# Pre-fill of the spare expert-output rows in DRAM, with additional semaphore waits across the SP, Pool, ACT and DVE streams

A Trainium2 kernel in raw Bass, reviewed for correctness before it was run.

## The reference

~~~python
import jax, jax.numpy as jnp
from jax import lax
import numpy as np
D_MODEL = 1024
BATCH = 1
SEQ = 1024
DEPTH = 1
ATT_HEADS = 8
ATT_HEAD_DIM = 64
ATT_WIDTH = ATT_HEADS * ATT_HEAD_DIM
Q_BLOCK = 128
CONV_WIDTH = 512
CONV_TAPS = 31
SC_WIDTH = 512
SC_TAPS = 3
N_BRANCH = 3
_IN_SIZES = (ATT_WIDTH, ATT_WIDTH, ATT_WIDTH, ATT_HEADS,
             CONV_WIDTH, CONV_WIDTH, SC_WIDTH, SC_WIDTH, SC_WIDTH)
IN_COLS = sum(_IN_SIZES)
IN_SPLITS = [sum(_IN_SIZES[:i + 1]) for i in range(len(_IN_SIZES) - 1)]
N_EXPERTS = 32
N_GROUPS = 8
EXPERTS_PER_GROUP = N_EXPERTS // N_GROUPS
TOP_K = 2
EXPERT_FF = 512
DISPATCH_BLOCK = 256
DEEPNORM_ALPHA = (2 * DEPTH) ** 0.25
DEEPNORM_BETA = (8 * DEPTH) ** -0.25
LN_EPS = 1e-5
kernel_name = "fox_conformer_shortconv_grouped_moe_deepnorm"
def layer_norm(x, g, b):
    xf = x.astype(jnp.float32)
    mu = jnp.mean(xf, axis=-1, keepdims=True)
    xc = xf - mu
    var = jnp.mean(xc * xc, axis=-1, keepdims=True)
    y = xc * lax.rsqrt(var + LN_EPS) * g.astype(jnp.float32) + b.astype(jnp.float32)
    return y.astype(x.dtype)
def causal_depthwise_conv(x, w):
    taps, chans = w.shape
    return lax.conv_general_dilated(
        x, w[:, None, :].astype(x.dtype), window_strides=(1,),
        padding=((taps - 1, 0),), dimension_numbers=("NWC", "WIO", "NWC"),
        feature_group_count=chans)
def fox_attention(q, k, v, f_logit):
    B, S, H, Dh = q.shape
    scale = Dh ** -0.5
    c = jnp.cumsum(jax.nn.log_sigmoid(f_logit.astype(jnp.float32)), axis=1)
    c = jnp.transpose(c, (0, 2, 1))
    q = jnp.transpose(q, (0, 2, 1, 3))
    k = jnp.transpose(k, (0, 2, 1, 3))
    v = jnp.transpose(v, (0, 2, 1, 3))
    outs = []
    for i in range(S // Q_BLOCK):
        lo, hi = i * Q_BLOCK, (i + 1) * Q_BLOCK
        qb = q[:, :, lo:hi]
        kb = k[:, :, :hi]
        vb = v[:, :, :hi]
        s = jnp.einsum("bhqd,bhkd->bhqk", qb, kb).astype(jnp.float32) * scale
        s = s + c[:, :, lo:hi, None] - c[:, :, None, :hi]
        mask = (lo + jnp.arange(Q_BLOCK))[:, None] >= jnp.arange(hi)[None, :]
        s = jnp.where(mask, s, -jnp.inf)
        p = jax.nn.softmax(s, axis=-1).astype(vb.dtype)
        outs.append(jnp.einsum("bhqk,bhkd->bhqd", p, vb))
    o = jnp.concatenate(outs, axis=2)
    return jnp.transpose(o, (0, 2, 1, 3)).reshape(B, S, H * Dh)
def hybrid_mixer(x, w_in, b_forget, conv_w, conv_b, conv_ln_g, conv_ln_b, sc_w,
                 w_branch, w_gate, b_gate, w_out):
    B, S, _ = x.shape
    z = x @ w_in
    q, k, v, f, glu_a, glu_g, sc_b, sc_c, sc_h = jnp.split(z, IN_SPLITS, axis=-1)
    shp = (B, S, ATT_HEADS, ATT_HEAD_DIM)
    br_att = fox_attention(q.reshape(shp), k.reshape(shp), v.reshape(shp), f + b_forget)
    u = glu_a * jax.nn.sigmoid(glu_g)
    u = causal_depthwise_conv(u, conv_w) + conv_b
    br_conv = jax.nn.silu(layer_norm(u, conv_ln_g, conv_ln_b))
    br_sc = sc_b * causal_depthwise_conv(sc_c * sc_h, sc_w)
    merged = None
    for n, br in enumerate((br_att, br_conv, br_sc)):
        gate = jax.nn.sigmoid(x @ w_gate[n] + b_gate[n])
        term = gate * (br @ w_branch[n])
        merged = term if merged is None else merged + term
    return merged @ w_out
def grouped_moe(x, w_router, b_router, w_up, w_down):
    B, S, D = x.shape
    T = B * S
    M = DISPATCH_BLOCK
    xt = x.reshape(T, D)
    logits = (xt @ w_router).astype(jnp.float32) + b_router.astype(jnp.float32)
    probs = jax.nn.softmax(logits, axis=-1).reshape(T, N_GROUPS, EXPERTS_PER_GROUP)
    vals, idx = lax.top_k(probs, TOP_K)
    best = jnp.argmax(vals.sum(-1), axis=-1)
    sel_vals = jnp.take_along_axis(vals, best[:, None, None], axis=1)[:, 0]
    sel_idx = jnp.take_along_axis(idx, best[:, None, None], axis=1)[:, 0] \
        + best[:, None] * EXPERTS_PER_GROUP
    gates = sel_vals / jnp.sum(sel_vals, axis=-1, keepdims=True)
    A = T * TOP_K
    e_flat = sel_idx.reshape(A).astype(jnp.int32)
    g_flat = gates.reshape(A)
    tok_flat = jnp.arange(A, dtype=jnp.int32) // TOP_K
    order = jnp.argsort(e_flat)
    e_sorted = e_flat[order]
    counts = jnp.bincount(e_flat, length=N_EXPERTS).astype(jnp.int32)
    padded = (counts + M - 1) // M * M
    pad_end = jnp.cumsum(padded)
    pad_start = pad_end - padded
    start = jnp.cumsum(counts) - counts
    dest = pad_start[e_sorted] + jnp.arange(A, dtype=jnp.int32) - start[e_sorted]
    n_blocks = (A + N_EXPERTS * (M - 1) + M - 1) // M
    P = n_blocks * M
    slot_tok = jnp.full((P,), T, jnp.int32).at[dest].set(tok_flat[order])
    slot_gate = jnp.zeros((P,), jnp.float32).at[dest].set(g_flat[order])
    block_expert = jnp.minimum(
        jnp.searchsorted(pad_end, jnp.arange(n_blocks, dtype=jnp.int32) * M, side="right"),
        N_EXPERTS - 1)
    x_pad = jnp.concatenate([xt, jnp.zeros((1, D), xt.dtype)], axis=0)
    xs = x_pad[slot_tok].reshape(n_blocks, M, D)
    def expert_block(args):
        xb, e = args
        a, g = jnp.split(xb @ w_up[e], 2, axis=-1)
        return (jax.nn.silu(g) * a) @ w_down[e]
    ys = lax.map(expert_block, (xs, block_expert)).reshape(P, D)
    out = jax.ops.segment_sum(ys * slot_gate[:, None].astype(ys.dtype), slot_tok,
                              num_segments=T + 1)[:T]
    return out.reshape(B, S, D)
def setup_inputs(seed: int = 0) -> dict:
    key = jax.random.key(seed)
    ks = jax.random.split(key, 24)
    f32 = jnp.float32
    L, D = DEPTH, D_MODEL
    nrm = lambda k, shape: jax.random.normal(k, shape, f32)
    x = nrm(ks[0], (BATCH, SEQ, D))
    w_in = nrm(ks[1], (L, D, IN_COLS)) * D ** -0.5
    b_forget = 3.0 + 0.1 * nrm(ks[2], (L, ATT_HEADS))
    conv_w = nrm(ks[3], (L, CONV_TAPS, CONV_WIDTH)) * CONV_TAPS ** -0.5
    conv_b = 0.02 * nrm(ks[4], (L, CONV_WIDTH))
    conv_ln_g = 1.0 + 0.02 * nrm(ks[5], (L, CONV_WIDTH))
    conv_ln_b = 0.02 * nrm(ks[6], (L, CONV_WIDTH))
    sc_w = nrm(ks[7], (L, SC_TAPS, SC_WIDTH)) * SC_TAPS ** -0.5
    w_branch = nrm(ks[8], (L, N_BRANCH, ATT_WIDTH, D)) * (ATT_WIDTH ** -0.5 * DEEPNORM_BETA)
    w_gate = nrm(ks[9], (L, N_BRANCH, D, D)) * D ** -0.5
    b_gate = 0.02 * nrm(ks[10], (L, N_BRANCH, D))
    w_out = nrm(ks[11], (L, D, D)) * (D ** -0.5 * DEEPNORM_BETA)
    ln1_g = 1.0 + 0.02 * nrm(ks[12], (L, D))
    ln1_b = 0.02 * nrm(ks[13], (L, D))
    w_up = nrm(ks[14], (L, N_EXPERTS, D, 2 * EXPERT_FF)) * D ** -0.5
    w_down = nrm(ks[15], (L, N_EXPERTS, EXPERT_FF, D)) * (EXPERT_FF ** -0.5 * DEEPNORM_BETA)
    ln2_g = 1.0 + 0.02 * nrm(ks[16], (L, D))
    ln2_b = 0.02 * nrm(ks[17], (L, D))
    w_router = nrm(ks[18], (D, N_EXPERTS)) * D ** -0.5
    b_router = 0.01 * nrm(ks[19], (N_EXPERTS,))
    return {"x": x, "w_in": w_in, "b_forget": b_forget, "conv_w": conv_w,
            "conv_b": conv_b, "conv_ln_g": conv_ln_g, "conv_ln_b": conv_ln_b,
            "sc_w": sc_w, "w_branch": w_branch, "w_gate": w_gate, "b_gate": b_gate,
            "w_out": w_out, "ln1_g": ln1_g, "ln1_b": ln1_b, "w_up": w_up,
            "w_down": w_down, "ln2_g": ln2_g, "ln2_b": ln2_b,
            "w_router": w_router, "b_router": b_router}
def reference(x, w_in, b_forget, conv_w, conv_b, conv_ln_g, conv_ln_b, sc_w,
              w_branch, w_gate, b_gate, w_out, ln1_g, ln1_b, w_up, w_down,
              ln2_g, ln2_b, w_router, b_router):
    for l in range(DEPTH):
        h = hybrid_mixer(x, w_in[l], b_forget[l], conv_w[l], conv_b[l], conv_ln_g[l],
                         conv_ln_b[l], sc_w[l], w_branch[l], w_gate[l], b_gate[l], w_out[l])
        x = layer_norm(DEEPNORM_ALPHA * x + h, ln1_g[l], ln1_b[l])
        m = grouped_moe(x, w_router, b_router, w_up[l], w_down[l])
        x = layer_norm(DEEPNORM_ALPHA * x + m, ln2_g[l], ln2_b[l])
    return x
_drawn_inputs = setup_inputs
def setup_inputs(seed=0):
    import zlib
    import numpy as np
    out = dict(_drawn_inputs(seed))
    spreads = {}
    factors = {'b_forget': 34.808,
     'conv_b': 3.859,
     'conv_ln_g': 4.329,
     'conv_ln_b': 7.729,
     'b_gate': 5.446,
     'ln2_g': 8.203,
     'ln2_b': 8.23}
    for name, (base, spread) in spreads.items():
        noise = np.random.default_rng([zlib.crc32(name.encode()), seed]).standard_normal(out[name].shape)
        drawn = base * np.exp(spread * noise) if base else spread * noise
        out[name] = __import__('jax').numpy.asarray(drawn.astype(out[name].dtype))
    for name, factor in factors.items():
        out[name] = (out[name] * factor).astype(out[name].dtype)
    return out
~~~

## The kernel before

This version passed the check below.

Parts that the change does not touch are left out, as marked.

~~~python
import numpy as np
import concourse.bass as bass
from concourse import mybir
from contextlib import ExitStack
FP32 = mybir.dt.float32
FP32R = mybir.dt.float32r
BF16 = mybir.dt.bfloat16
I32 = mybir.dt.int32
ALU = mybir.AluOpType
ACT = mybir.ActivationFunctionType
AX = mybir.AxisListType
P = 128
SEQ = 1024
D = 1024
KT = D // P
TT = SEQ // P
HALF = 512
HEADS, DH = 8, 64
W = 512
CT = W // P
CTAPS, STAPS = 31, 3
NBR = 3
# ... lines 23 to 25 left out
KC = 4
RING = 4
RING5 = 3
ROW_CONVW = 0
ROW_SCW = CTAPS
ROW_CONVB = ROW_SCW + STAPS
ROW_LNG = ROW_CONVB + 1
ROW_LNB = ROW_LNG + 1
ROW_BGATE = ROW_LNB + 1
ROWS = ROW_BGATE + NBR * D // W
NE, NG, EPG, TOPK = 32, 8, 4, 2
FF = 512
NBLK = NE + (SEQ * TOPK) // P
UPT, DNT = D // P, FF // P
XT = UPT + DNT
RRAW, RSPL = 12, 6
ALPHA = 2.0 ** 0.25
EPS = 1e-5
MASKED = -1e30
KB = 1024
PASSES = 3
CONV_LINKS = CTAPS + STAPS
LN_D = 5
KINDS = ("g", "a", "c", "h", "b", "q", "k", "v")
COL = dict(g=G0, a=A0, c=C0, h=H0, b=B0, q=Q0, k=K0, v=V0)
NCH = 2 * len(KINDS)
def program(nc, x, w_in, b_forget, conv_w, conv_b, conv_ln_g, conv_ln_b, sc_w,
# ... lines 53 to 58 left out
    def sem(name):
        return ctx.enter_context(nc.semaphore(name))
    with ctx:
        ctx.enter_context(nc.sbuf_tensor("whole_map", [P, 207 * KB // 4], FP32))
# ... lines 63 to 69 left out
        w_hi = at("w_hi", [P, RING, KC, P], FP32R, 152)
        w_lo = at("w_lo", [P, RING, KC, P], FP32R, 160)
        upad = at("upad", [P, CTAPS - 1 + SEQ], FP32, 168)
        sg = at("sg", [P, SEQ], FP32, 173)
# ... lines 74 to 89 left out
        mask_b = at("mask_b", [P, 2 * P], BF16, 204.75)
        cols = at("cols", [P, ROWS, CT], FP32, 205.25)
        bf = at("bf", [HEADS, 1], FP32, 206)
        stat = at("stat", [P, 2, 16], FP32, 206.125)
# ... lines 94 to 97 left out
        AUG = DH + 2
# ... lines 99 to 107 left out
        merged = at("merged", [P, KT, SEQ], FP32, 80)
        br_hi = at("br_hi", [P, CT, SEQ], FP32R, 168)
        br_lo = at("br_lo", [P, CT, SEQ], FP32R, 184)
        gate_s = at("gate_s", [P, SEQ], FP32, 200)
        wo_raw = at("wo_raw", [P, 4, D], FP32, 64)
# ... lines 113 to 141 left out
        ev = at("ev", [P, 8, NE], FP32, 164)
        biota = at("biota", [P, NBLK], FP32, 165)
        bmap = at("bmap", [P, NBLK, NE], FP32, 166)
        byt = at("byt", [P, 8, TT], FP32, 172.5)
        zeros_i = at("zeros_i", [P, (NBLK + 1) * 2], I32, 173)
        ones_e = at("ones_e", [P, NE], FP32, 174)
        dest_i = at("dest_i", [P, TOPK, TT], I32, 203)
        pairs = at("pairs", [P, TOPK, TT, 2], I32, 203.125)
        expert_i = at("expert_i", [P, NBLK], I32, 203.375)
        last_i = at("last_i", [P, 1], I32, 203.625)
        e_raw = at("e_raw", [P, RRAW, D], FP32, 0)
# ... lines 153 to 161 left out
        ye = at("ye", [P, D], FP32, 116)
        slots = at("slots", [P, NBLK + 1, 2], I32, 120)
        tok_i = at("tok_i", [P, 1], I32, 120.5)
        comb = at("comb", [P, TT, D], FP32, 140)
        zout = at("zout", [P, 2, D], FP32, 124)
        lng2 = at("lng2", [P, D], FP32, 132)
        lnb2 = at("lnb2", [P, D], FP32, 136)
        ps = ctx.enter_context(nc.psum_tensor("ps", [P, 8, HALF], FP32))
        forget_d = nc.dram_tensor("forget_d", [HEADS, 2, 2, SEQ], FP32, kind="Internal").ap()
        x1_d = nc.dram_tensor("x1_d", [SEQ, D], FP32, kind="Internal").ap()
        slot_d = nc.dram_tensor("slot_d", [(NBLK + 1) * P, 2], I32, kind="Internal").ap()
        y_d = nc.dram_tensor("y_d", [NBLK * P, D], FP32, kind="Internal").ap()
        x_in, rows_in, wf_in, forget_out = sem("x_in"), sem("rows_in"), sem("wf_in"), sem("forget_out")
        consts, pads, xt_t, xt_h, xt_l = sem("consts"), sem("pads"), sem("xt_t"), sem("xt_h"), sem("xt_l")
        cols_t, cols_ok, wf_h, wf_l, f_mm, f_act, f_dve = (sem(n) for n in (
            "cols_t", "cols_ok", "wf_h", "wf_l", "f_mm", "f_act", "f_dve"))
        raw_in = [sem(f"raw_in{i}") for i in range(RING)]
        hi_ok = sem("hi_ok")
        lo_ok = sem("lo_ok")
        w_used = sem("w_used")
        evac = [sem("evac0"), sem("evac1")]
        conv_chain = sem("conv_chain")
        ln_stats = sem("ln_stats")
        ln_t, ln_dve, ln_t2, ln_act = sem("ln_t"), sem("ln_dve"), sem("ln_t2"), sem("ln_act")
        qk_in, v_in = sem("qk_in"), sem("v_in")
        qk_h, qk_l = sem("qk_h"), sem("qk_l")
        v_t, v_h, v_l = sem("v_t"), sem("v_h"), sem("v_l")
        s_ok, max_ok, exp_ok, inv_ok, norm_ok = sem("s_ok"), sem("max_ok"), sem("exp_ok"), sem("inv_ok"), sem("norm_ok")
        t_ok, pt_h, pt_l, o_ok, o_out = sem("t_ok"), sem("pt_h"), sem("pt_l"), sem("o_ok"), sem("o_out")
        raw5_in = [sem(f"raw5_in{i}") for i in range(RING5)]
        hi5, lo5, used5 = sem("hi5"), sem("lo5"), sem("used5")
        br_h, br_l, gate_ok, merge_ok, merge_chain = sem("br_h"), sem("br_l"), sem("gate_ok"), sem("merge_ok"), sem("merge_chain")
        wo_in = [sem(f"wo_in{i}") for i in range(4)]
        wo_h, wo_l, par6_in, xres_in = sem("wo_h"), sem("wo_l"), sem("par6_in"), sem("xres_in")
        ms_h, ms_l, y_mm, y1_ok, ln6, z6, g6, x1_ok, x1_out = (sem(n) for n in (
            "ms_h", "ms_l", "y_mm", "y1_ok", "ln6", "z6", "g6", "x1_ok", "x1_out"))
        rt_t1, rt_c, rt_mm, lg_ok = sem("rt_t1"), sem("rt_c"), sem("rt_mm"), sem("lg_ok")
# ... lines 199 to 204 left out
        th_ok, ht_h, ht_l, ye_ok, ye_out = sem("th_ok"), sem("ht_h"), sem("ht_l"), sem("ye_ok"), sem("ye_out")
        par9_in, comb_in, comb_s = sem("par9_in"), sem("comb_in"), sem("comb_s")
        add1 = [sem(f"add1_{t}") for t in range(TT)]
        add2 = [sem(f"add2_{t}") for t in range(TT)]
# ... lines 209 to 215 left out
        def bank3(t):
            return (t + 4) % TT
        def nkeys(r):
            return 2 * (r // 2) + 2
        @block.sync
        def _(sp):
            for t in range(TT):
                sp.dma_start(x_raw[:, t, :], x[0, t * P:(t + 1) * P, :]).then_inc(x_in, 16)
            for lo, hi, src in ((ROW_CONVW, ROW_SCW, conv_w[0]), (ROW_SCW, ROW_CONVB, sc_w[0]), (ROW_CONVB, ROW_LNG, conv_b),
                                (ROW_LNG, ROW_LNB, conv_ln_g), (ROW_LNB, ROW_BGATE, conv_ln_b),
                                (ROW_BGATE, ROWS, b_gate[0].rearrange("n (h w) -> (n h) w", w=W))):
                sp.dma_start(rows[lo:hi, :], src).then_inc(rows_in, 16)
            sp.dma_start(wf_raw[:], w_in[0, :, F0:A0].rearrange("(k p) n -> p k n", p=P),
                         allow_slow_non_contiguous=True).then_inc(wf_in, 16)
            sp.dma_start(bf[:], b_forget.rearrange("a h -> h a"), allow_slow_non_contiguous=True).then_inc(wf_in, 16)
            with nc.sync.Fori(0, CT) as i:
                for c in range(NCH):
                    kind, half = KINDS[c // 2], c % 2
                    sp.wait_ge(lo_ok, i * NCH + c + 1)
                    src = w_in[0, half * KC * P:(half + 1) * KC * P, bass.ds(i * P + COL[kind], P)]
                    sp.dma_start(w_raw[:, c % RING], src.rearrange("(k p) n -> p k n", p=P)).then_inc(raw_in[c % RING], 16)
            sp.wait_ge(ln_act, TT)
            sp.wait_ge(evac[1], 1 + CT * len(KINDS) // 2)
            sp.wait_ge(forget_out, 64)
            with nc.sync.Fori(0, HEADS // 2) as i:
                sp.wait_ge(v_l, i + 1)
                sp.dma_start(vt_raw[:], qkv[:, bass.ds(2 * CT + i, 1), :].rearrange("p a n -> p (a n)")).then_inc(v_in, 16)
                for u in range(2):
                    sp.wait_ge(qk_l, 2 * i + u + 1)
                    for s in range(2):
                        sp.dma_start(qk_raw[0:DH, s, :], qkv[u * DH:(u + 1) * DH, bass.ds(s * CT + i, 1), :].rearrange("p a n -> p (a n)")).then_inc(qk_in, 16)
                    sp.dma_start(qk_raw[DH:AUG, :, :], forget_d[bass.ds(2 * i + u, 1)].rearrange("a s r n -> (a r) s n")).then_inc(qk_in, 16)
            sp.wait_ge(o_out, HEADS * TT // 2 + 1)
            for n in range(NBR):
                with nc.sync.Fori(0, KT) as i:
                    for c in range(RING5):
                        sp.wait_ge(lo5, (n * KT + i) * RING5 + c + 1)
                        if c < 2:
                            src = w_gate[0, n, c * KC * P:(c + 1) * KC * P, bass.ds(i * P, P)]
                        else:
                            src = w_branch[0, n, :, bass.ds(i * P, P)]
                        sp.dma_start(w_raw[:, c], src.rearrange("(k p) n -> p k n", p=P)).then_inc(raw5_in[c], 16)
                if n == 0:
                    sp.wait_ge(br_l, 1)
# ... lines 260 to 268 left out
            sp.dma_start(lnb1[:], ln1_b[0].partition_broadcast(P)).then_inc(par6_in, 16)
            with nc.sync.Fori(0, TT) as t:
                sp.wait_ge(y1_ok, t + 1)
                sp.dma_start(x_res[:], x[0, bass.ds(t * P, P), :]).then_inc(xres_in, 16)
                sp.wait_ge(x1_ok, t + 1)
                sp.dma_start(x1_d[bass.ds(t * P, P), :], x1[:]).then_inc(x1_out, 16)
            def load(n, s0, src):
                sp.wait_ge(e_l, n + 1)
                sp.dma_start(e_raw[:, s0 % RRAW, :], src).then_inc(eraw_in[s0 % RRAW], 16)
            sp.wait_ge(y_mm, TT)
            for s in range(UPT):
# ... lines 280 to 285 left out
            sp.dma_start(comb[:], x1_d.rearrange("(t p) n -> p t n", p=P)).then_inc(comb_in, 16)
            last_b = nc.sync.value_load(last_i[0:1, 0:1], min_val=NE - 1, max_val=NBLK - 1)
            with nc.sync.Fori(1, last_b + 1) as b:
                up_e = nc.sync.value_load(expert_i[0:1, bass.ds(b, 1)], min_val=0, max_val=NE - 1)
                dn_e = nc.sync.value_load(expert_i[0:1, bass.ds(b - 1, 1)], min_val=0, max_val=NE - 1)
                for s in range(XT):
                    n = UPT + (b - 1) * XT + s
                    if s < UPT:
                        src = w_up[0, bass.ds(up_e, 1), s * P:(s + 1) * P, :]
                    else:
                        src = w_down[0, bass.ds(dn_e, 1), (s - UPT) * P:(s - UPT + 1) * P, :]
                    load(n, UPT + s, src.rearrange("a p n -> (a p) n"))
            last_e = nc.sync.value_load(expert_i[0:1, bass.ds(last_b, 1)], min_val=0, max_val=NE - 1)
            for s in range(DNT):
                src = w_down[0, bass.ds(last_e, 1), s * P:(s + 1) * P, :]
                load(UPT + last_b * XT + s, UPT + s, src.rearrange("a p n -> (a p) n"))
            for t in range(TT):
                sp.wait_ge(out_ok, t + 1)
                sp.dma_start(out[0, t * P:(t + 1) * P, :], zout[:, t % 2, :]).then_inc(out_dma[t % 2], 16)
            for u in range(2):
                sp.wait_ge(out_dma[u], 16 * TT // 2)
        @block.gpsimd
        def _(pool):
            nc.gpsimd.memset(ident[:], 0.0).then_inc(consts, 1)
            nc.gpsimd.memset(mask_b[:, 0:P], 0.0).then_inc(consts, 1)
            nc.gpsimd.memset(mask_b[:, P:2 * P], MASKED).then_inc(consts, 1)
            pool.wait_ge(consts, 3)
            nc.gpsimd.affine_select(out=ident[:], in_=ident[:], compare_op=ALU.not_equal, fill=1.0,
                                    base=0, pattern=[[-1, P]], channel_multiplier=1).then_inc(consts, 1)
            nc.gpsimd.affine_select(out=mask_b[:, 0:P], in_=mask_b[:, 0:P], compare_op=ALU.is_ge, fill=MASKED,
                                    base=0, pattern=[[-1, P]], channel_multiplier=1).then_inc(consts, 1)
            pool.wait_ge(consts, 5)
            nc.gpsimd.tensor_copy(ident_b[:], ident[:]).then_inc(consts, 1)
            nc.gpsimd.memset(eps[:], EPS).then_inc(consts, 1)
            nc.gpsimd.memset(upad[:, 0:CTAPS - 1], 0.0).then_inc(pads, 1)
            nc.gpsimd.memset(hpad[:, 0:STAPS - 1], 0.0).then_inc(pads, 1)
            pool.wait_ge(f_dve, 4)
            for side, row, src in ((0, 0, fc), (0, 1, fe), (1, 0, fe), (1, 1, fz)):
                pool.dma_start(forget_d[:, side, row, :], src[:]).then_inc(forget_out, 16)
            with nc.gpsimd.Fori(0, HEADS // 2) as i:
                for g in range(2 * TT):
                    r, n = g % TT, i * 2 * TT + g
                    pool.wait_ge(inv_ok, n + 1)
                    cut = prob[:, g % 2, 0:nkeys(r) * P]
                    nc.gpsimd.tensor_scalar(cut, cut, rinv[:, g % 2:g % 2 + 1], None, ALU.mult).then_inc(norm_ok, 1)
            pool.wait_ge(merge_ok, NBR * KT + 1)
            nc.gpsimd.iota(kneg[:], [[0, TT], [0, NG], [-1, EPG]], base=EPG, channel_multiplier=0,
                           allow_small_or_imprecise_dtypes=True).then_inc(r_const, 1)
            nc.gpsimd.iota(gneg[:], [[0, TT], [-1, NG]], base=NG, channel_multiplier=0,
                           allow_small_or_imprecise_dtypes=True).then_inc(r_const, 1)
            nc.gpsimd.iota(thr[:], [[0, NE], [P, TT - 1]], base=P, channel_multiplier=0,
                           allow_small_or_imprecise_dtypes=True).then_inc(r_const, 1)
            nc.gpsimd.iota(biota[:], [[1, NBLK]], base=0, channel_multiplier=0,
                           allow_small_or_imprecise_dtypes=True).then_inc(r_const, 1)
            for k in range(TOPK):
                nc.gpsimd.iota(pairs[:, k, :, 0:1].rearrange("p t a -> p (t a)"), [[P, TT]], base=0,
                               channel_multiplier=1).then_inc(r_const, 1)
            nc.gpsimd.memset(one_b[:], 1.0).then_inc(r_const, 1)
            nc.gpsimd.memset(ones_e[:], 1.0).then_inc(r_const, 1)
            nc.gpsimd.memset(zeros_i[:], 0).then_inc(r_const, 1)
            pool.wait_ge(r_const, 9)
            nc.gpsimd.affine_select(out=tri_b[:], in_=one_b[:], compare_op=ALU.is_ge, fill=0.0,
                                    base=-1, pattern=[[1, P]], channel_multiplier=-1).then_inc(r_const, 1)
            pool.dma_start(slot_d.rearrange("(p a) b -> p (a b)", p=P), zeros_i[:]).then_inc(zero_out, 16)
            pool.wait_ge(zero_out, 16)
            pool.wait_ge(r_done, 1)
            for t in range(TT):
                for k in range(TOPK):
                    nc.gpsimd.indirect_dma_start(
                        out=slot_d, out_offset=bass.IndirectOffsetOnAxis(ap=dest_i[:, k, t:t + 1], axis=0),
                        in_=pairs[:, k, t, :], in_offset=None).then_inc(scat, 16)
            pool.wait_ge(scat, 16 * TT * TOPK)
            pool.sem_inc(scat_all, 1)
            pool.wait_ge(x1_out, 16 * TT)
            last_b = nc.gpsimd.value_load(last_i[0:1, 0:1], min_val=NE - 1, max_val=NBLK - 1)
            pool.wait_ge(comb_in, 16)
            nc.gpsimd.tensor_scalar(comb[:], comb[:], ALPHA, None, ALU.mult).then_inc(comb_s, 1)
            def gather(b):
                pool.dma_start(slots[:, bass.ds(b, 1), :].rearrange("p a k -> p (a k)"),
                               slot_d[bass.ds(b * P, P), :]).then_inc(slot_in, 16)
                pool.wait_ge(slot_in, 16 * (b + 1))
                nc.gpsimd.tensor_copy(tok_i[:], slots[:, bass.ds(b, 1), 0:1].rearrange("p a k -> p (a k)")).then_inc(tok_ok, 1)
                pool.wait_ge(tok_ok, b + 1)
                pool.wait_ge(tx_ok, b + 1)
                nc.gpsimd.indirect_dma_start(out=xg[:], out_offset=None, in_=x1_d,
                                             in_offset=bass.IndirectOffsetOnAxis(ap=tok_i[:], axis=0)).then_inc(xg_in, 16)
            gather(0)
            with nc.gpsimd.Fori(1, last_b + 2) as b:
                pool.wait_ge(xg_in, 16 * b)
                gather(b)
            pool.wait_ge(ye_out, 16 * last_b + 32)
            for t in range(TT):
                nc.gpsimd.indirect_dma_start(
                    out=comb[:, t, :], out_offset=None, in_=y_d,
                    in_offset=bass.IndirectOffsetOnAxis(ap=dest_i[:, 0, t:t + 1], axis=0), compute_op=ALU.add).then_inc(add1[t], 16)
            for t in range(TT):
                pool.wait_ge(add1[t], 16)
                nc.gpsimd.indirect_dma_start(
                    out=comb[:, t, :], out_offset=None, in_=y_d,
                    in_offset=bass.IndirectOffsetOnAxis(ap=dest_i[:, 1, t:t + 1], axis=0), compute_op=ALU.add).then_inc(add2[t], 16)
        @block.tensor
        def _(pe):
            def product(o, terms, nk, cut, start, stop):
                for k in nk:
                    for n, (st, mv) in enumerate(terms):
                        for h, c0, c1 in cut:
                            last = nc.tensor.matmul(o(h, c1 - c0), st(k), mv(k, c0, c1),
                                                    start=start and k == nk[0] and n == 0,
                                                    stop=h in stop and k == nk[-1] and n == PASSES - 1)
                return last
            HALVES = ((0, 0, HALF), (1, HALF, 2 * HALF))
            pe.sem_inc(w_used, RING)
            pe.sem_inc(used5, RING5)
            pe.sem_inc(e_used, RSPL)
            pe.sem_inc(tx_ok, 1)
            pe.wait_ge(consts, 6)
            pe.wait_ge(x_in, 16 * TT)
            for t in range(TT):
                if t >= 2:
# ... lines 405 to 408 left out
            pe.wait_ge(rows_in, 16 * 6)
            for j in range(CT):
                last = nc.tensor.transpose(ps[:, 4, j * ROWS:(j + 1) * ROWS], rows[:, j * P:(j + 1) * P], ident[0:ROWS, 0:ROWS])
            last.then_inc(cols_t, 1)
            pe.wait_ge(xt_l, TT)
            pe.wait_ge(wf_l, 1)
            product(lambda h, n: ps[0:HEADS, 6 + h, :],
                    [(lambda k, w=w: w[:, k, :], lambda k, a, b, v=v: v[:, k, a:b]) for w, v in ((wf_hi, xt_hi), (wf_hi, xt_lo), (wf_lo, xt_hi))],
                    range(KT), HALVES, True, (0, 1)).then_inc(f_mm, 1)
            with nc.tensor.Fori(0, CT) as i:
                for c in range(NCH):
                    tile, half = c // 2, c % 2
                    if half == 0:
                        pe.wait_ge(evac[tile % 2], i * (len(KINDS) // 2) + tile // 2 + 1)
                    pe.wait_ge(lo_ok, i * NCH + c + 1 + RING)
                    product(lambda h, n: ps[:, 2 * (tile % 2) + h, :],
                            [(lambda k, w=w: w[:, c % RING, k - half * KC, :], lambda k, a, b, v=v: v[:, k, a:b])
                             for w, v in ((w_hi, xt_hi), (w_hi, xt_lo), (w_lo, xt_hi))],
                            range(half * KC, (half + 1) * KC), HALVES, half == 0, (0, 1) if half else ()).then_inc(w_used, 1)
            pe.wait_ge(conv_chain, CT * CONV_LINKS)
            for t in range(TT):
                if bank3(t) == 0:
                    pe.wait_ge(evac[0], 1 + CT * len(KINDS) // 2)
                    pe.wait_ge(evac[1], 1 + CT * len(KINDS) // 2)
                for j in range(CT):
                    last = nc.tensor.transpose(ps[:, bank3(t), j * P:(j + 1) * P], conv[:, j, t * P:(t + 1) * P], ident[:])
                last.then_inc(ln_t, 1)
            for t in range(TT):
                pe.wait_ge(ln_dve, t + 2)
                for j in range(CT):
                    last = nc.tensor.transpose(ps[:, bank3(t), j * P:(j + 1) * P], yln[:, t % 2, j * P:(j + 1) * P], ident[:])
                last.then_inc(ln_t2, 1)
            with nc.tensor.Fori(0, HEADS // 2) as i:
                pe.wait_ge(v_in, 16 * (i + 1))
                pe.wait_ge(pt_l, i * 2 * TT + 1)
# ... lines 444 to 485 left out
            for m in range(NBR):
                with nc.tensor.Fori(0, KT) as i:
                    for c in range(RING5):
# ... lines 489 to 496 left out
                        product(lambda h, n: ps[:, (0 if c < 2 else 2) + h, :],
                                [(lambda k, w=w: w[:, c, k - k0, :], lambda k, a, b, v=v: v[:, k, a:b])
                                 for w, v in ((w_hi, mh), (w_hi, ml), (w_lo, mh))],
                                range(k0, k0 + KC), HALVES, c != 1, (0, 1) if c else ()).then_inc(used5, 1)
            def project(t):
                pe.wait_ge(ms_l, t + 1)
# ... lines 503 to 576 left out
        def _(act):
# ... lines 578 to 596 left out
            def take_out(i, tile):
                kind, b = KINDS[tile], 2 * (tile % 2)
                if kind not in "gcqkv":
                    return
                act.wait_ge(w_used, i * NCH + 2 * tile + 2 + RING)
                if kind == "g":
                    ins = nc.scalar.activation(sg[:], flat(b), ACT.Sigmoid)
# ... lines 604 to 610 left out
            with nc.scalar.Fori(0, CT) as i:
                for c in range(NCH):
                    act.wait_ge(raw_in[c % RING], i * (16 * NCH // RING) + 16 * (c // RING + 1))
                    act.wait_ge(w_used, i * NCH + c + 1)
                    nc.scalar.activation(w_hi[:, c % RING], w_raw[:, c % RING], ACT.Copy).then_inc(hi_ok, 1)
                    if c >= 3 and c % 2 == 1:
                        take_out(i, (c - 3) // 2)
                take_out(i, len(KINDS) - 1)
            act.wait_ge(ln_stats, 2 * TT)
            act.wait_ge(consts, 7)
            nc.scalar.activation(rstd3[:], aggr3[:, :, 1:2].rearrange("p t a -> p (t a)"), ACT.Sqrt, bias=eps[:]).then_inc(std3, 1)
            for t in range(TT):
# ... lines 623 to 626 left out
                last.then_inc(ln_act, 1)
            with nc.scalar.Fori(0, HEADS // 2) as i:
                def split_qk(u):
                    act.wait_ge(qk_in, 48 * (2 * i + u + 1))
# ... lines 631 to 636 left out
                for g in range(2 * TT + 3):
                    t = g - 2
                    if t >= 2 and t % 2 == 0:
                        u, r = (t - 2) // TT, (t - 2) % TT
                        act.wait_ge(o_ok, i * TT + t // 2)
                        nc.scalar.activation(qkv[u * DH:(u + 1) * DH, bass.ds(i, 1), r * P:(r + 2) * P].rearrange("p a n -> p (a n)"),
                                             ps[u * DH:(u + 1) * DH, 6, 0:2 * P], ACT.Copy).then_inc(o_out, 1)
                    if 0 <= t < 2 * TT:
# ... lines 645 to 655 left out
            for m in range(NBR):
                if m == 0:
                    act.wait_ge(o_out, HEADS * TT // 2 + 1)
                else:
                    act.wait_ge(used5, m * KT * RING5 + RING5)
                src = (qkv[:, 0:CT, :], conv[:], sc[:])[m]
                nc.scalar.activation(br_hi[:], src, ACT.Copy).then_inc(br_h, 1)
                with nc.scalar.Fori(0, KT) as i:
                    for c in range(RING5):
                        n = (m * KT + i) * RING5 + c
# ... lines 666 to 669 left out
                    act.wait_ge(merge_ok, m * KT + i + 1)
                    bias = cols[:].rearrange("p r j -> p (r j)")[:, bass.ds(i + (ROW_BGATE + 2 * m) * CT, 1)]
                    nc.scalar.activation(gate_s[:], flat(0), ACT.Sigmoid, bias=bias).then_inc(gate_ok, 1)
            def split_ms(t):
                nc.scalar.activation(ms_hi[:], merged[:, :, bass.ds(t * P, P)], ACT.Copy).then_inc(ms_h, 1)
            def norm6(t):
                act.wait_ge(ln6, LN_D * t + 3)
# ... lines 677 to 691 left out
            norm6(0)
            with nc.scalar.Fori(1, TT - 1) as t:
                act.wait_ge(y_mm, t + 1)
                split_ms(t + 1)
# ... lines 696 to 715 left out
            def result(b1, extra=0):
                act.wait_ge(e_used, UPT + b1 * XT + RSPL - extra)
                act.wait_ge(ye_out, 16 * b1)
                nc.scalar.activation(ye[:], flat(2), ACT.Copy, scale=slots[:].bitcast(FP32)[:, bass.ds(b1 - 1, 1), 1:2]
                                     .rearrange("p a k -> p (a k)")).then_inc(ye_ok, 1)
                act.wait_ge(ye_ok, b1 + 1)
                act.dma_start(y_d[bass.ds((b1 - 1) * P, P), :], ye[:]).then_inc(ye_out, 16)
            def step(b):
                for s in range(XT):
                    n = UPT + (b - 1) * XT + s
                    split(n, UPT + s, 16 * ((b - 1) + (UPT + s) // RRAW + 1))
                    if s == 3 and not isinstance(b, int):
                        result(b - 1)
                    if s == 7:
                        split_h(b - 1)
                silu(b, UPT + (b - 1) * XT + UPT)
                split_x(b + 1)
            act.wait_ge(r_done, 1)
            last_b = nc.scalar.value_load(last_i[0:1, 0:1], min_val=NE - 1, max_val=NBLK - 1)
            split_x(0)
            for s in range(UPT):
                split(s, s, 16)
            silu(0, UPT)
            split_x(1)
            step(1)
            with nc.scalar.Fori(2, last_b + 1) as b:
                step(b)
            for s in range(DNT):
                split(UPT + last_b * XT + s, UPT + s, 16 * (last_b + (UPT + s) // RRAW + 1))
            result(last_b)
            split_h(last_b)
            result(last_b + 1, UPT)
            for t in range(TT):
                st = stat[:, t % 2, :]
                act.wait_ge(ln9, LN_D * t + 3)
                nc.scalar.activation(st[:, 14:15], st[:, 13:14], ACT.Sqrt, bias=eps[:]).then_inc(std9, 1)
                act.wait_ge(ln9, LN_D * (t + 1))
                nc.scalar.activation(comb[:, t, :], comb[:, t, :], ACT.Identity, bias=stat[:, t % 2, 15:16],
                                     scale=stat[:, t % 2, 14:15]).then_inc(z9, 1)
        @block.vector
        def _(dve):
            def col(row, j):
                return cols[:].rearrange("p r j -> p (r j)")[:, bass.ds(j + row * CT, 1)]
            class Chain:
                def __init__(self, s, start=0):
                    self.s, self.start, self.n = s, start, 0
                def __call__(self, ins):
                    self.n += 1
                    ins.then_inc(self.s, 1)
                    dve.wait_ge(self.s, self.start + self.n)
            dve.sem_inc(lo_ok, RING)
            dve.sem_inc(evac[1], 1)
            dve.sem_inc(v_l, 1)
# ... lines 769 to 781 left out
            dve.wait_ge(cols_t, 1)
            nc.vector.tensor_copy(cols[:], ps[:, 4, 0:CT * ROWS].rearrange("p (j r) -> p r j", j=CT)).then_inc(cols_ok, 1)
            link = Chain(f_dve)
            dve.wait_ge(f_act, 4)
# ... lines 786 to 791 left out
            def take_out(i, tile, link):
                kind, b = KINDS[tile], 2 * (tile % 2)
                if kind not in "ahb":
                    return
                dve.wait_ge(w_used, i * NCH + 2 * tile + 2 + RING)
                if kind == "a":
                    dve.wait_ge(evac[0], i * 4 + 2)
                    nc.vector.tensor_tensor(upad[:, CTAPS - 1:], flat(b), sg[:], ALU.mult).then_inc(evac[tile % 2], 1)
                    dve.wait_ge(evac[1], i * 4 + 2)
                elif kind == "h":
                    dve.wait_ge(evac[0], i * 4 + 3)
                    nc.vector.tensor_tensor(hpad[:, STAPS - 1:], flat(b), cbuf[:], ALU.mult).then_inc(evac[tile % 2], 1)
# ... lines 804 to 807 left out
                else:
                    dst = sc[:, bass.ds(i, 1), :].rearrange("p a n -> p (a n)")
                    nc.vector.tensor_tensor(dst, flat(b), scacc[:], ALU.mult).then_inc(evac[tile % 2], 1)
            with nc.vector.Fori(0, CT) as i:
                link = Chain(conv_chain, i * CONV_LINKS)
                dst = conv[:, bass.ds(i, 1), :].rearrange("p a n -> p (a n)")
                taps = list(range(CTAPS))
                for c in range(NCH):
                    dve.wait_ge(hi_ok, i * NCH + c + 1)
                    nc.vector.tensor_tensor(w_lo[:, c % RING], w_raw[:, c % RING], w_hi[:, c % RING], ALU.subtract).then_inc(lo_ok, 1)
                    if c >= 3 and c % 2 == 1:
                        take_out(i, (c - 3) // 2, link)
# ... lines 820 to 836 left out
            for t in range(TT):
                if t >= 2:
                    dve.wait_ge(ln_t2, t - 1)
                nc.vector.tensor_scalar(yln[:, t % 2, :], ps[:, bank3(t), :], aggr3[:, t, 0:1], rstd3[:, t:t + 1],
                                        ALU.subtract, ALU.mult).then_inc(ln_dve, 1)
            with nc.vector.Fori(0, HEADS // 2) as i:
                def split_qk(u):
                    dve.wait_ge(qk_h, 2 * i + u + 1)
# ... lines 845 to 865 left out
            for m in range(NBR):
                dve.wait_ge(br_h, m + 1)
                src = (qkv[:, 0:CT, :], conv[:], sc[:])[m]
                nc.vector.tensor_tensor(br_lo[:], src, br_hi[:], ALU.subtract).then_inc(br_l, 1)
                def split5(i, c):
                    dve.wait_ge(hi5, (m * KT + i) * RING5 + c + 1)
                    nc.vector.tensor_tensor(w_lo[:, c], w_raw[:, c], w_hi[:, c], ALU.subtract).then_inc(lo5, 1)
                def merge(i):
                    dve.wait_ge(used5, (m * KT + i + 1) * RING5 + RING5)
                    dve.wait_ge(gate_ok, m * KT + i + 2)
                    dst = merged[:, bass.ds(i, 1), :].rearrange("p a n -> p (a n)")
                    if m == 0:
                        nc.vector.tensor_tensor(dst, flat(2), gate_s[:], ALU.mult).then_inc(merge_ok, 1)
                    else:
                        nc.vector.tensor_tensor(gate_s[:], flat(2), gate_s[:], ALU.mult).then_inc(merge_chain, 1)
                        dve.wait_ge(merge_chain, (m - 1) * KT + i + 1)
                        nc.vector.tensor_tensor(dst, dst, gate_s[:], ALU.add).then_inc(merge_ok, 1)
                for c in range(RING5):
                    split5(0, c)
                with nc.vector.Fori(1, KT) as i:
                    split5(i, 0)
                    split5(i, 1)
                    merge(i - 1)
                    split5(i, 2)
                merge(KT - 1)
            def split_ms(t):
                dve.wait_ge(ms_h, t + 1)
                nc.vector.tensor_tensor(ms_lo[:], merged[:, :, bass.ds(t * P, P)], ms_hi[:], ALU.subtract).then_inc(ms_l, 1)
            def statistics(src, st, link, std, count):
                link(nc.vector.bn_stats(st[:, 0:6], src[:, 0:HALF]))
                link(nc.vector.bn_stats(st[:, 6:12], src[:, HALF:D]))
                link(nc.vector.bn_aggr(st[:, 12:14], st[:, 0:12]))
                dve.wait_ge(std, count)
                link(nc.vector.reciprocal(st[:, 14:15], st[:, 14:15]))
                link(nc.vector.tensor_scalar(st[:, 15:16], st[:, 12:13], st[:, 14:15], -1.0, ALU.mult, ALU.mult))
            def residual(t):
                dve.wait_ge(y_mm, t + 1)
                dve.wait_ge(xres_in, 16 * (t + 1))
                nc.vector.scalar_tensor_tensor(y1[:], x_res[:], ALPHA, flat(0), ALU.mult, ALU.add).then_inc(y1_ok, 1)
                dve.wait_ge(y1_ok, t + 2)
            def norm6(t, x1_used):
                link = Chain(ln6, LN_D * t)
                statistics(y1, stat[:, 0, :], link, std6, t + 1)
                assert link.n == LN_D
                dve.wait_ge(z6, t + 1)
                nc.vector.tensor_tensor(y1[:], y1[:], lng1[:], ALU.mult).then_inc(g6, 1)
                dve.wait_ge(g6, t + 1)
                if x1_used:
                    dve.wait_ge(rt_t1, t)
                    dve.wait_ge(x1_out, 16 * t)
                nc.vector.tensor_tensor(x1[:], y1[:], lnb1[:], ALU.add).then_inc(x1_ok, 1)
            def take_logits(t):
                dve.wait_ge(rt_mm, t + 1)
                nc.vector.tensor_tensor(logits[:, bass.ds(t, 1), :].rearrange("p a n -> p (a n)"), ps[:, 6, 0:NE],
                                        b_rt[:], ALU.add).then_inc(lg_ok, 1)
            for k in range(KT):
# ... lines 922 to 927 left out
            norm6(0, False)
            with nc.vector.Fori(1, TT - 1) as t:
                residual(t)
                split_ms(t + 1)
# ... lines 932 to 944 left out
            V = nc.vector
# ... lines 946 to 1060 left out
_INS = ["x", "w_in", "b_forget", "conv_w", "conv_b", "conv_ln_g", "conv_ln_b", "sc_w", "w_branch", "w_gate",
        "b_gate", "w_out", "ln1_g", "ln1_b", "w_up", "w_down", "ln2_g", "ln2_b", "w_router", "b_router"]
def kernel(**inputs):
# ... lines 1064 to 1067 left out
    args = [nc.dram_tensor(n, a.shape, mybir.dt.from_np(a.dtype), kind="ExternalInput").ap() for n, a in arrays.items()]
    out = nc.dram_tensor("out_0", (1, SEQ, D), FP32, kind="ExternalOutput").ap()
# ... lines 1070 to 1072 left out
~~~

## The change

The change gives the last 16 blocks of `y_d` defined contents before the expert phase, by copying rows of `x` into them from the Pool queue in four 512-row pieces paced by `w_used`. A new semaphore `fill_out` counts the copies, and ACT waits for all of them before it starts the expert phase and writes its own results to `y_d`. Further waits on `consts`, `x_in` and `comb_s` state dependencies explicitly in the weight stream, the softmax normalisation, the gathers, the final accumulation and the layer-norm statistics.

~~~diff
--- before.py
+++ after.py
@@ -176,8 +176,9 @@
         cols_t, cols_ok, wf_h, wf_l, f_mm, f_act, f_dve = (sem(n) for n in (
             "cols_t", "cols_ok", "wf_h", "wf_l", "f_mm", "f_act", "f_dve"))
         raw_in = [sem(f"raw_in{i}") for i in range(RING)]
         hi_ok = sem("hi_ok")
+        fill_out = sem("fill_out")
         lo_ok = sem("lo_ok")
         w_used = sem("w_used")
         evac = [sem("evac0"), sem("evac1")]
         conv_chain = sem("conv_chain")
@@ -230,10 +231,11 @@
             sp.dma_start(bf[:], b_forget.rearrange("a h -> h a"), allow_slow_non_contiguous=True).then_inc(wf_in, 16)
             with nc.sync.Fori(0, CT) as i:
                 for c in range(NCH):
                     kind, half = KINDS[c // 2], c % 2
+                    src = w_in[0, half * KC * P:(half + 1) * KC * P, bass.ds(i * P + COL[kind], P)]
                     sp.wait_ge(lo_ok, i * NCH + c + 1)
-                    src = w_in[0, half * KC * P:(half + 1) * KC * P, bass.ds(i * P + COL[kind], P)]
+                    sp.wait_ge(x_in, 16)
                     sp.dma_start(w_raw[:, c % RING], src.rearrange("(k p) n -> p k n", p=P)).then_inc(raw_in[c % RING], 16)
             sp.wait_ge(ln_act, TT)
             sp.wait_ge(evac[1], 1 + CT * len(KINDS) // 2)
             sp.wait_ge(forget_out, 64)
@@ -321,12 +323,18 @@
             nc.gpsimd.memset(hpad[:, 0:STAPS - 1], 0.0).then_inc(pads, 1)
             pool.wait_ge(f_dve, 4)
             for side, row, src in ((0, 0, fc), (0, 1, fe), (1, 0, fe), (1, 1, fz)):
                 pool.dma_start(forget_d[:, side, row, :], src[:]).then_inc(forget_out, 16)
+            fill_rows = (NBLK - NE) * P // CT
+            with nc.gpsimd.Fori(0, CT) as i:
+                pool.wait_ge(w_used, i * NCH + 1 + RING)
+                pool.wait_ge(consts, 7)
+                pool.dma_start(y_d[bass.ds(i * fill_rows + NE * P, fill_rows), :], x[0, 0:fill_rows, :]).then_inc(fill_out, 16)
             with nc.gpsimd.Fori(0, HEADS // 2) as i:
                 for g in range(2 * TT):
                     r, n = g % TT, i * 2 * TT + g
                     pool.wait_ge(inv_ok, n + 1)
+                    pool.wait_ge(consts, 7)
                     cut = prob[:, g % 2, 0:nkeys(r) * P]
                     nc.gpsimd.tensor_scalar(cut, cut, rinv[:, g % 2:g % 2 + 1], None, ALU.mult).then_inc(norm_ok, 1)
             pool.wait_ge(merge_ok, NBR * KT + 1)
             nc.gpsimd.iota(kneg[:], [[0, TT], [0, NG], [-1, EPG]], base=EPG, channel_multiplier=0,
@@ -363,18 +371,21 @@
             def gather(b):
                 pool.dma_start(slots[:, bass.ds(b, 1), :].rearrange("p a k -> p (a k)"),
                                slot_d[bass.ds(b * P, P), :]).then_inc(slot_in, 16)
                 pool.wait_ge(slot_in, 16 * (b + 1))
+                pool.wait_ge(consts, 7)
                 nc.gpsimd.tensor_copy(tok_i[:], slots[:, bass.ds(b, 1), 0:1].rearrange("p a k -> p (a k)")).then_inc(tok_ok, 1)
                 pool.wait_ge(tok_ok, b + 1)
                 pool.wait_ge(tx_ok, b + 1)
+                pool.wait_ge(consts, 7)
                 nc.gpsimd.indirect_dma_start(out=xg[:], out_offset=None, in_=x1_d,
                                              in_offset=bass.IndirectOffsetOnAxis(ap=tok_i[:], axis=0)).then_inc(xg_in, 16)
             gather(0)
             with nc.gpsimd.Fori(1, last_b + 2) as b:
                 pool.wait_ge(xg_in, 16 * b)
                 gather(b)
             pool.wait_ge(ye_out, 16 * last_b + 32)
+            pool.wait_ge(comb_s, 1)
             for t in range(TT):
                 nc.gpsimd.indirect_dma_start(
                     out=comb[:, t, :], out_offset=None, in_=y_d,
                     in_offset=bass.IndirectOffsetOnAxis(ap=dest_i[:, 0, t:t + 1], axis=0), compute_op=ALU.add).then_inc(add1[t], 16)
@@ -731,8 +742,9 @@
                 silu(b, UPT + (b - 1) * XT + UPT)
                 split_x(b + 1)
             act.wait_ge(r_done, 1)
             last_b = nc.scalar.value_load(last_i[0:1, 0:1], min_val=NE - 1, max_val=NBLK - 1)
+            act.wait_ge(fill_out, 16 * CT)
             split_x(0)
             for s in range(UPT):
                 split(s, s, 16)
             silu(0, UPT)
@@ -893,8 +905,9 @@
                 nc.vector.tensor_tensor(ms_lo[:], merged[:, :, bass.ds(t * P, P)], ms_hi[:], ALU.subtract).then_inc(ms_l, 1)
             def statistics(src, st, link, std, count):
                 link(nc.vector.bn_stats(st[:, 0:6], src[:, 0:HALF]))
                 link(nc.vector.bn_stats(st[:, 6:12], src[:, HALF:D]))
+                dve.wait_ge(consts, 7)
                 link(nc.vector.bn_aggr(st[:, 12:14], st[:, 0:12]))
                 dve.wait_ge(std, count)
                 link(nc.vector.reciprocal(st[:, 14:15], st[:, 14:15]))
                 link(nc.vector.tensor_scalar(st[:, 15:16], st[:, 12:13], st[:, 14:15], -1.0, ALU.mult, ALU.mult))
~~~

## The check

The check is the build for the chip, then a run in the instruction-level simulator with its race detector on. The run must end, and the outputs must be finite and agree with the reference within bounds. The ways it can end:

A. it passes
B. a data race: two accesses to the same memory (SBUF, PSUM or DRAM) that nothing orders, a PSUM bank conflict among them
C. a semaphore race: a wait that different increments can meet, or an increment or clear that is not ordered with a wait and can change what the wait sees
D. deadlock or hang: instructions wait on each other for ever, whether the build finds the cycle, the simulator stops, or the run times out
E. NaN or inf turns up in an output or on the way
F. wrong values: finite, but they differ from the reference by more than the check allows
G. a read of memory that was never written or still holds another tile's data, or an access out of bounds
H. the build refuses the kernel: no space, an operand or instruction that the hardware rules do not allow, or a check of the builder such as low-precision accumulation
I. the chip stops the program with an error

## The review, before the run

**Fill of `y_d`: shape and bounds.** `NBLK` is 32 + 2048/128 = 48, so `fill_rows` is 16·128/4 = 512. The four trips write rows 4096 + 512·i, ending at 6144 = 48·128, which is exactly the end of `y_d`. The source `x[0, 0:fill_rows, :]` is 512 of 1024 rows, the same FP32 dtype and shape. This is safe.

**Fill against ACT's result stores.** The stores `act.dma_start(y_d[bass.ds((b1 - 1) * P, P), :], ye[:])` can reach blocks 32 to 47, so they overlap the fill. `act.wait_ge(fill_out, 16 * CT)` asks for 64, which is all four DMAs, and it stands before every call of `result`. Because the wait is for the full total, completion order among the four fills does not matter. Safe.

**Fill against the final gathers.** Pool never waits on `fill_out`. The order comes through ACT: `fill_out`, then ACT's stores, then `pool.wait_ge(ye_out, 16 * last_b + 32)`. Rows filled but not overwritten are not named by `dest_i`, so values do not change.

**Pacing and deadlock.** `pool.wait_ge(w_used, i * NCH + 1 + RING)` needs 5, 21, 37 and 53. PE adds 4 at the start and 64 in the projection loop, reaching 68. Up to that point PE needs from Pool only `consts`, `pads` and the like, all issued before the fill loop. The `forget_out` DMAs are also issued earlier, so SP's `sp.wait_ge(forget_out, 64)` still completes. No cycle.

**Waits on `consts`.** Three memsets, two selects, a copy and the `eps` memset give 7, all from Pool, in program order. Each `wait_ge(consts, 7)` asks for the final count. It holds on Pool, and on DVE inside `statistics` it only repeats a settled fact. `pool.wait_ge(comb_s, 1)` follows Pool's single increment, issued earlier in its own stream.

**Moved `src` line.** It only builds an access pattern from the same loop variable. No effect.

**`sp.wait_ge(x_in, 16)` in the weight loop.** This place deserves the least trust. SP issues eight loads `sp.dma_start(x_raw[:, t, :], ...).then_inc(x_in, 16)` back to back, so `x_in` ends at 128. The existing consumer waits for the total: `pe.wait_ge(x_in, 16 * TT)`. The new wait asks for 16 while up to eight loads are in flight.

Nothing settles `x_in` before that wait. In trip `i = 0`, `c = 0` the preceding `sp.wait_ge(lo_ok, 1)` is met by `dve.sem_inc(lo_ok, RING)` at the start of DVE's stream. The same holds for `c` = 1 to 3. Later chunks are probably ordered after all eight loads, because DVE's `xt_lo` preparation appears to precede its loop, but the first four waits are not.

The Trainium skill's page "DMA: Bandwidth & Descriptors" states that DMAs from one issuing engine do not complete in FIFO order. It adds that a count shared by several DMAs in flight does not say which has landed. Any of the eight loads can therefore supply the 16.

The rest of the kernel avoids this shape. `raw_in` has one semaphore per ring slot and `add1` one per tile, while `rows_in`, `wf_in` and `scat` are waited on at full totals.

No data depends on the new wait: the weight loads write `w_raw`, and `x_raw` readers still wait for 128. So values stay right and no memory race follows. What remains is the ambiguous wait itself, which a detector that follows semaphores should report early in the run. If it treats one queue's DMAs as ordered, the version passes.

**Numerics, PSUM, SBUF.** No arithmetic, bank or tile address changes. One more semaphore should stay within the 256 on the core, of which some are reserved.

Chances: A 0.30, B 0.04, C 0.60, D 0.02, E 0.005, F 0.01, G 0.01, H 0.01, I 0.005.

Forecast: C

## The result

The version failed with a semaphore race.

~~~text
SemaphoreRace: SP (I-5215) waits for semaphore $100 x_in >= 16, which can be met by SP (I-157) (incremented it to 16) and also by SP (I-164) (incremented it to 128): on hardware the wait may pass after either.
~~~

## The repair

A later version passed the same check. Against the failing version:

~~~diff
--- before.py
+++ after.py
@@ -228,19 +228,19 @@
                 sp.dma_start(rows[lo:hi, :], src).then_inc(rows_in, 16)
             sp.dma_start(wf_raw[:], w_in[0, :, F0:A0].rearrange("(k p) n -> p k n", p=P),
                          allow_slow_non_contiguous=True).then_inc(wf_in, 16)
             sp.dma_start(bf[:], b_forget.rearrange("a h -> h a"), allow_slow_non_contiguous=True).then_inc(wf_in, 16)
             with nc.sync.Fori(0, CT) as i:
                 for c in range(NCH):
                     kind, half = KINDS[c // 2], c % 2
                     src = w_in[0, half * KC * P:(half + 1) * KC * P, bass.ds(i * P + COL[kind], P)]
                     sp.wait_ge(lo_ok, i * NCH + c + 1)
-                    sp.wait_ge(x_in, 16)
+                    sp.wait_ge(wf_in, 32)
                     sp.dma_start(w_raw[:, c % RING], src.rearrange("(k p) n -> p k n", p=P)).then_inc(raw_in[c % RING], 16)
             sp.wait_ge(ln_act, TT)
             sp.wait_ge(evac[1], 1 + CT * len(KINDS) // 2)
             sp.wait_ge(forget_out, 64)
             with nc.sync.Fori(0, HEADS // 2) as i:
                 sp.wait_ge(v_l, i + 1)
                 sp.dma_start(vt_raw[:], qkv[:, bass.ds(2 * CT + i, 1), :].rearrange("p a n -> p (a n)")).then_inc(v_in, 16)
                 for u in range(2):
                     sp.wait_ge(qk_l, 2 * i + u + 1)
~~~

## Why

**The fault.** SP starts with eight loads of `x`, written as `sp.dma_start(x_raw[:, t, :], x[0, t * P:(t + 1) * P, :]).then_inc(x_in, 16)` for `t` in `range(TT)`. With `TT` = 8, the semaphore ends at 8 · 16 = 128. No wait stands between these loads.

The change then puts `sp.wait_ge(x_in, 16)` before each weight load. That threshold is one eighth of the total.

**Why the count is ambiguous.** Two things make it ambiguous here: several increments can still be pending at the wait, and the threshold can be met by more than one of them. Both hold.

- SP issues the `x`, row, `wf_raw` and `bf` loads and goes straight into the weight loop.
- In the first trip, at `c` = 0, the line above the new wait asks `lo_ok` for 1. DVE's `dve.sem_inc(lo_ok, RING)` gives 4 at the start of its stream, so that line passes without any load of `x` having landed.
- The same credit covers `c` = 1 to 3.

So SP can stand at `x_in >= 16` with all eight loads in flight, and the 16 can come from any one of them or, on a chip, from partial increments of several.

**The message.** It says the wait "can be met by SP (I-157) (incremented it to 16) and also by SP (I-164) (incremented it to 128)". The numbers 157 to 164 span eight instructions and the values run from 16 to 128, which fits the eight `x_raw` loads. The waiter is on SP and asks for 16, which matches the added line. The number I-5215 itself cannot be counted out from the printed code.

**The repair.** One line changes: `sp.wait_ge(x_in, 16)` becomes `sp.wait_ge(wf_in, 32)`. Two DMAs increment `wf_in`, the loads of `wf_raw` and of `bf`, each by 16. A wait for 32 is a wait for both, so it can pass only when every increment has arrived, in whatever order. SP issues both loads before the loop, so the wait cannot hang. It asks for the same 32 in every trip, and no printed line adds more.

This cures the ambiguity instead of hiding it, since the partial count is gone. It does not establish that the weight loads need any such wait. They move `w_in` into `w_raw` and read neither `x_raw`, `wf_raw` nor `bf`. The version before had no wait there except `lo_ok` and passed.

Two other repairs follow from the same reasoning: deleting the line, or raising it to `16 * TT`. Both are not run.

**Lines that have nothing to do with it.** The repair leaves these as they were and the later version passed:

- the fill of `y_d` and `fill_out`;
- the waits for `consts` at 7;
- the wait for `comb_s`;
- the moved `src` line.

**What is not settled.** The message names only the first and last of the eight increments. It does not show how the checker treats the six between, nor in which trips beyond the reported wait it would object.

## On a chip

The early pass is possible on a chip too: the Trainium skill's page "DMA: Bandwidth & Descriptors" says that DMAs of one issuing engine need not complete in order, and that a count shared by DMAs in flight does not tell which has landed. No wrong value is visible in the code, because the guarded load does not read `x_raw`, PE waits for `16 * TT`, and the version without the wait passed. Harm would come if a consumer relied on the 16 to mean that tile 0, or any other tile, had landed, and no printed line does.

## The review in hindsight

The review was right in letter and in place. The deciding step was to set "`x_in` ends at 128" against a wait for 16, and then to ask whether anything settled the count first; `dve.sem_inc(lo_ok, RING)` showed that the preceding wait did not. It also separated the ambiguous wait from a memory race by noting that no data depends on it, which kept the forecast off B.

One claim went further than the print. The review says that `wf_in` is "waited on at full totals", but no wait on `wf_in` appears in the lines printed for it, which show its creation and the two increments. The forecast did not rest on this.

## What to carry to other kernels

When a change adds a wait on an existing semaphore, add up all its increments and compare the sum with the threshold. If several DMAs share the semaphore and can be in flight together, a threshold below the sum can be met by any of them, or on a chip by partial increments of several, even when one engine issued them in order. Wait for the full total of the DMAs that can be in flight together or give each DMA its own semaphore, and check this also for a wait that protects no data, since the checker objects to the wait itself. When a wait stands above it in the code, check whether an initial credit lets that one pass at once.
